# A change to a kernel

A Trainium2 kernel in Tile. Each change is traced through the code before it is run; then its result is given, and at the end why.

## The inputs

From the reference program:

~~~python
D_MODEL = 2048
BATCH = 1
SEQ = 512
DEPTH = 1
CHUNK = 64
N_META = 16
D_RWKV = 1024
RWKV_HEAD = 64
N_RWKV_HEADS = D_RWKV // RWKV_HEAD
D_DECAY_LORA = 64
D_AAA_LORA = 64
D_CONV = 1024
CONV_GROUP = 64
CONV_WIDTH = 3
RMS_EPS = 1e-6
LNX_EPS = 64e-5
RW_COLS = 4 * D_RWKV + D_DECAY_LORA + D_AAA_LORA
CV_COLS = 4 * D_CONV
IN_COLS = RW_COLS + CV_COLS
D_MIX = D_RWKV + D_CONV
kernel_name = "hymba_rwkv7_shortconv_block"
_drawn_inputs = setup_inputs
def setup_inputs(seed: int = 0) -> dict:
    key = jax.random.key(seed)
    ks = jax.random.split(key, 20)
    f32 = jnp.float32
    x = jax.random.normal(ks[0], (BATCH, SEQ, D_MODEL), f32)
    meta_tokens = jax.random.normal(ks[1], (N_META, D_MODEL), f32)
    norm_in_g = 1.0 + 0.05 * jax.random.normal(ks[2], (DEPTH, D_MODEL), f32)
    w_in = jax.random.normal(ks[3], (DEPTH, D_MODEL, IN_COLS), f32) * D_MODEL ** -0.5
    mu_shift = jax.random.uniform(ks[4], (DEPTH, RW_COLS), f32)
    w0 = jax.random.uniform(ks[5], (DEPTH, D_RWKV), f32, minval=-6.0, maxval=1.0)
    w_lora_up = jax.random.normal(ks[6], (DEPTH, D_DECAY_LORA, D_RWKV), f32) * D_DECAY_LORA ** -0.5
    a0 = 0.1 * jax.random.normal(ks[7], (DEPTH, D_RWKV), f32)
    a_lora_up = jax.random.normal(ks[8], (DEPTH, D_AAA_LORA, D_RWKV), f32) * D_AAA_LORA ** -0.5
    k_k = 0.85 + 0.05 * jax.random.normal(ks[9], (DEPTH, D_RWKV), f32)
    k_a = 1.0 + 0.05 * jax.random.normal(ks[10], (DEPTH, D_RWKV), f32)
    r_k = 0.1 * jax.random.normal(ks[11], (DEPTH, N_RWKV_HEADS, RWKV_HEAD), f32)
    lnx_g = 1.0 + 0.05 * jax.random.normal(ks[12], (DEPTH, D_RWKV), f32)
    lnx_b = 0.01 * jax.random.normal(ks[13], (DEPTH, D_RWKV), f32)
    conv_w = jax.random.normal(ks[14], (DEPTH, CONV_WIDTH, D_CONV), f32) * CONV_WIDTH ** -0.5
    w_out = jax.random.normal(ks[15], (DEPTH, D_MIX, D_MODEL), f32) * D_MIX ** -0.5
    norm_f_g = 1.0 + 0.05 * jax.random.normal(ks[16], (D_MODEL,), f32)
    return {"x": x, "meta_tokens": meta_tokens, "norm_in_g": norm_in_g, "w_in": w_in,
            "mu_shift": mu_shift, "w0": w0, "w_lora_up": w_lora_up, "a0": a0,
            "a_lora_up": a_lora_up, "k_k": k_k, "k_a": k_a, "r_k": r_k,
            "lnx_g": lnx_g, "lnx_b": lnx_b, "conv_w": conv_w, "w_out": w_out,
            "norm_f_g": norm_f_g}
def setup_inputs(seed=0):
    import zlib
    import numpy as np
    out = dict(_drawn_inputs(seed))
    spreads = {}
    factors = {'w_lora_up': 3.754,
     'a0': 5.063,
     'k_k': 12.272,
     'k_a': 3.761,
     'lnx_g': 3.981,
     'lnx_b': 28.445}
    for name, (base, spread) in spreads.items():
        noise = np.random.default_rng([zlib.crc32(name.encode()), seed]).standard_normal(out[name].shape)
        drawn = base * np.exp(spread * noise) if base else spread * noise
        out[name] = __import__('jax').numpy.asarray(drawn.astype(out[name].dtype))
    for name, factor in factors.items():
        out[name] = (out[name] * factor).astype(out[name].dtype)
    return out
~~~

## The kernel

This version passes the check below. Parts that the changes do not touch are left out, as marked.

~~~python
from contextlib import ExitStack, nullcontext
import numpy as np
import concourse.bass as bass
import concourse.tile as tile
from concourse import mybir
from concourse._compat import with_exitstack
F32 = mybir.dt.float32
F32R = mybir.dt.float32r
I32 = mybir.dt.int32
AF = mybir.ActivationFunctionType
ALU = mybir.AluOpType
AX = mybir.AxisListType
PSUM = bass.MemoryType.PSUM
DRAM = bass.MemoryType.DRAM
P = 128
# ... lines 16 to 20 left out
CH = 64
NCH = SEQ // CH + 1
LP = NCH * CH
NPAIR = 8
# ... lines 25 to 32 left out
OPW = 6 * CH
O_AR, O_KK, O_BR, O_X = 0, 128, 256, 320
SCR = NCH * 8 * BLK + 64
FW = dict(
    evac=34, start=1062, lora=2200, gram=8800, meta={0: 2000}, gram_b=13500, gram2=5500, misc=2000, v=2000, vt=1000, solve=24500, more={0: 5500, 2: 2400},
    tr=3200, lev=3000, cp=4200, out=1500, begin=19500, p=2900, u=2900, s=4200, mid=1000, last=3700, mix=2600,
# ... lines 39 to 63 left out
def shift_of(what, i, part):
# ... lines 65 to 70 left out
def hymba_kernel(ctx: ExitStack, tc: tile.TileContext, xt, xtok, front, w_in, w_out, pv, lup, cst, msk, gf, out):
# ... lines 72 to 83 left out
    opd = [dp.tile([NCH * P * OPW], F32, tag=f"opd{j}", name=f"opd{j}", bufs=1) for j in range(NPAIR)]
# ... lines 85 to 133 left out
    keep = ctx.enter_context(tc.tile_pool(name="keep", bufs=1, side="right"))
# ... lines 135 to 151 left out
    pi = ph1.enter_context(tc.tile_pool(name="pi", bufs=1, space=PSUM))
# ... lines 153 to 162 left out
    pwarm = pi.tile([P, 512], F32, tag="ser", name="pwarm")
# ... lines 164 to 179 left out
    def split_x(kt, cols=slice(0, L)):
        gain = ng[:, kt : kt + 1]
        nc.scalar.activation(xh[:, kt, cols], raw[kt][:, cols], AF.Copy, scale=gain)
# ... lines 183 to 195 left out
    def split_piece(n, a, t):
        hi, lo = quarters[2 * n]
        cols = slice(a, a + t.shape[1])
# ... lines 199 to 221 left out
    with tc.manual_schedule(engines={mybir.EngineType.DVE, mybir.EngineType.Activation}):
        split_piece(0, 0, fr[0][:, KT : KT + P])
        split_x(0, slice(0, 272))
        split_x(0, slice(272, L))
# ... lines 226 to 308 left out
    def steps(ps, ranges, k4, q, ks=range(4), rs_=range(2)):
        hi, lo = quarters[q]
        for r, (a, b) in enumerate(ranges):
            if r not in rs_:
                continue
            for k in ks:
                kt = 4 * k4 + k
                w = slice(k * P, (k + 1) * P)
# ... lines 317 to 321 left out
    def banks(ranges, name, pool, tag):
        return [pool.tile([P, b - a], F32, tag=tag, name=f"ps_{name}_{r}") for r, (a, b) in enumerate(ranges)]
    def next_banks():
        what, i = plan[state["tile"] + 1]
        return [pm.tile([P, 512], F32, tag="main", name=f"ps_{what}{i}_{r}") for r in range(2)]
# ... lines 327 to 341 left out
    def scaled(ranges, ps, dst, base):
        if len(ranges) == 2 and ps[0].shape[1] == SEQ // 2:
            n = ps[1].shape[1] - SEQ // 2
            e = (tp if n == 4 else cq).tile([P, n], F32, tag=f"ex{n}", name="ex", bufs=2)
            with ahead():
# ... lines 347 to 360 left out
    def shift_full(ps, m, name, dst):
# ... lines 362 to 365 left out
        nc.scalar.activation(sh, pr[:, 0:L], AF.Copy, scale=col(V_MU, m))
# ... lines 367 to 370 left out
    def shift_real(ps, m, name, dst):
# ... lines 372 to 374 left out
        nc.scalar.activation(sh, pr[:, 1 : SEQ + 1], AF.Copy, scale=col(V_MU, m))
# ... lines 376 to 380 left out
    def gate(g, name):
        th = tm(f"th_{name}")[:, 0:SEQ]
        nc.scalar.activation(th, g, AF.Tanh, scale=0.5)
# ... lines 384 to 397 left out
    def use(what, i, ps):
# ... lines 399 to 416 left out
        elif what == "h":
# ... lines 418 to 424 left out
            nc.scalar.activation(cv, u[:, 0:SEQ], AF.Copy, scale=col(V_CW, i))
# ... lines 426 to 452 left out
    def token_scale_sums():
        pss = pi.tile([P, 8], F32, tag="misc", name="pss")
# ... lines 455 to 464 left out
        nc.gpsimd.tensor_copy(yb, var[:, 1, 0:5].unsqueeze(2).to_broadcast([P, 5, P]))
        return yb
    def token_scale(yb, part):
        prs = pi.tile([P, 512], F32, tag="misc", name="prs")
        if part == 0:
# ... lines 470 to 477 left out
    def mains():
# ... lines 479 to 481 left out
        pd = [pi.tile([P, SEQ], F32, tag="ser", name="ps_B0")]
# ... lines 483 to 493 left out
        for k4 in range(1, 4):
            for n, (ps, rg) in enumerate(four):
# ... lines 496 to 498 left out
                if (k4, n) == (3, 3):
                    for ks, part in ((range(1), 0), (range(1, 3), 4), (range(3, 4), None)):
                        yield from steps(ps, rg, k4, 2 * h + k4 % 2, ks)
                        if part is not None:
                            token_scale(yb, part)
                        if part == 4:
# ... lines 505 to 541 left out
    def fill(ns):
        while ns > 0:
            seen = len(ready)
            t = step()
            if t is None:
                return
            ns -= t
            if len(ready) > seen:
                ns += FW["evac"]
# ... lines 551 to 553 left out
    def low_rank(i, j, up, w0, name, pad):
# ... lines 555 to 557 left out
        for a, b in ((0, 272), (272, L)):
            z = pz.tile([P, b - a], F32, tag="tz", name=f"{name}_{a}")
            nc.tensor.matmul(z, hi[:, j], la[:, j, a:b], start=True, stop=False)
            nc.tensor.matmul(z, lo[:, j], la[:, j, a:b], start=False, stop=True)
            with tc.high_priority(offset=AHEAD):
                if a == 0:
                    nc.scalar.activation(t[:, 0:META], z[:, 0:META], AF.Tanh, bias=w0, scale=0.5)
                    nc.scalar.activation(t[:, CH : 5 * CH], z[:, META:272], AF.Tanh, bias=w0, scale=0.5)
                else:
                    nc.scalar.activation(t[:, 5 * CH : LP], z, AF.Tanh, bias=w0, scale=0.5)
            fill(FW["lora"])
        return t
    def ahead():
        return tc.high_priority(offset=AHEAD)
# ... lines 572 to 587 left out
    heads = [(h, slice(64 * h, 64 * h + 64), slice(64 - 64 * h, 128 - 64 * h)) for h in range(2)]
    place = [(i % 2) * 4 + i // 2 for i in range(NPAIR)]
    dd = keep.tile([P, NCH, NPAIR], F32, name="dd")
    def spot(i, row, rows_n, c0, cn, step, o, n):
        d = opd[i]
        return bass.AP(
            tensor=d.tensor, offset=d.offset + (c0 * P + row) * OPW + o, ap=[[OPW, rows_n], [step * P * OPW, cn], [1, n]]
        )
    def stash(i, src, o, n, row=0, rows_n=P, c0=0, cn=NCH, step=1):
# ... lines 597 to 604 left out
    def prepare(i):
# ... lines 606 to 612 left out
        fill(FW["start"] if i else 6700)
# ... lines 614 to 619 left out
        nc.scalar.activation(e1[:, :, 1 : CH + 1], c3(cc), AF.Exp, scale=ALPHA)
        e2 = tr(f"e2{i}")
        nc.scalar.activation(e2, cc, AF.Exp, scale=-ALPHA)
# ... lines 623 to 636 left out
        nc.gpsimd.tensor_copy(dd[:, :, place[i]], e1[:, :, CH])
# ... lines 638 to 647 left out
        nc.scalar.activation(sq, k, AF.Square, scale=col(V_KK, i))
        rh, rl = split(r, f"rk{i}", SEQ)
        fill(FW["gram_b" if p else "gram"] + FW["meta"].get(i, 0))
# ... lines 651 to 658 left out
        def gram(z, c, c0):
            for h, hs, ho in heads:
                nc.tensor.matmul(
                    z[h][:, c - c0],
                    bk[hs, c, h : h + 2, :].rearrange("p a s -> p (a s)"),
                    ar[hs, c].rearrange("p a s -> p (a s)"),
                    start=True, stop=True,
                )
        def gram_meta():
            z = early or next_banks()
            norms = key_norms(z[0][:, 96 : 96 + NS]) if late else None
            for h, hs, ho in heads:
                nc.tensor.matmul(
                    z[h][:, 0:META],
                    bk[hs, 0, h : h + 2, :].rearrange("p a s -> p (a s)"),
                    ar[hs, 0, 0, 0:META],
# ... lines 675 to 679 left out
            with ahead():
# ... lines 681 to 684 left out
            with ahead():
# ... lines 686 to 696 left out
        def masked(z, c0, c1):
            with ahead():
                for h in range(2):
                    nc.vector.tensor_tensor(
                        out=gt[:, h, c0:c1],
                        in0=z[h],
                        in1=gmask[:, h].unsqueeze(1).to_broadcast([P, c1 - c0, P]),
# ... lines 704 to 710 left out
        zc = [pi.tile([P, 4, P], F32, tag=("misc", "ser")[h], name=f"g{i}_5_{h}") for h in range(2)]
# ... lines 712 to 717 left out
        fill(FW["gram2"] - FW["meta"].get(i, 0))
        zb = pi.tile([P, SEQ], F32, tag="ser", name=f"zb{i}")
# ... lines 720 to 722 left out
        fill(FW["misc"])
# ... lines 724 to 739 left out
        stash_later(1500, i, ar.rearrange("p c a s -> p c (a s)"), O_AR, 2 * CH)
        for h, hs, ho in heads:
            stash_later(5500 + 1000 * h, i, gt[ho, h], O_KK, 2 * CH, 64 * h, 64)
            stash_later(7500 + 1000 * h, i, gt[hs, h, :, CH:P], O_BR, CH, 64 * h, 64)
# ... lines 744 to 794 left out
        for h, hs, ho in heads:
# ... lines 796 to 809 left out
        fill(FW["v"])
# ... lines 811 to 822 left out
        fill(FW["vt"])
        return dict(gt=gt, xT=xT, xo=xo, i=i)
    def invert(two):
        first = two[0]["i"]
        both = range(2)
        fill(FW["solve"] + FW["more"].get(first, 0))
        run_pending(float("inf"))
        xn = [tr(f"xn{t['i']}") for t in two]
        with ahead():
# ... lines 832 to 837 left out
        ts_ = [tr(f"ts{first}_{e}")[:, 0 : 8 * CH].rearrange("p (n s) -> p n s", s=CH) for e in range(2)]
        for t in ts_:
            nc.gpsimd.memset(t, 0.0)
        fill(FW["tr"])
        z = [pz.tile([P, 8, 2, 16], F32, tag="tz", name=f"t{first}_{e}") for e in range(2)]
        for q in both:
            for k in range(4):
                for e, c in ((0, 2 * k + 2), (1, 2 * k + 1)):
                    for h, hs, ho in heads:
                        nc.tensor.matmul(
                            z[e][ho if e else hs, 4 * q + k], two[q]["gt"][hs, h, c, 0:CH],
                            blocks16(xn[q][hs, c * CH : (c + 1) * CH], 0), start=True, stop=True,
                        )
        with ahead():
            for e in range(2):
                nc.scalar.copy(ts_[e].rearrange("p n (b s) -> p n b s", s=16)[:, :, 0:4:2], z[e])
        fill(FW["lev"])
        z = [pz.tile([P, 8, 2, 16], F32, tag="tz", name=f"z{first}_{e}") for e in range(2)]
        for q in both:
            xT, xo = two[q]["xT"], two[q]["xo"]
            for k in range(4):
                for h, hs, ho in heads:
                    nc.tensor.matmul(
                        z[0][hs, 4 * q + k], ts_[0][hs, 4 * q + k], blocks16(xT[hs, 2 * k + 2], 1), start=True, stop=True
                    )
                for h, hs, ho in heads:
                    nc.tensor.matmul(
                        z[1][hs, 4 * q + k], ts_[1][ho, 4 * q + k], blocks16(xo[ho, k], 1), start=True, stop=True
                    )
        quads = [(h, slice(64 * h, 64 * h + 32), slice(64 * h + 32, 64 * h + 64)) for h in range(2)]
        other = [slice(96, 128), slice(32, 64)]
        xm = [cq.tile([P, NCH - 1, 32], F32, tag=f"xm{q}", name=f"xm{two[q]['i']}") for q in both]
        with ahead():
            for q in both:
                xT, xo = two[q]["xT"], two[q]["xo"]
                for e in range(2):
                    nc.vector.copy_predicated(
                        xT[:, 2 - e : NCH : 2].rearrange("p c (b s) -> p c b s", s=16)[:, :, 1:4:2],
                        blocks16(ms, 1).unsqueeze(1).to_broadcast([P, 4, 2, 16]), z[e][:, 4 * q : 4 * q + 4],
                    )
                nc.vector.transpose(xm[q], xT[:, 1:NCH, 0:32])
            for q in both:
                xT, xo = two[q]["xT"], two[q]["xo"]
                for h, lo, hi in quads:
                    nc.vector.tensor_copy(xo[other[h], :, 32:CH], xT[hi, 1 : NCH - 1 : 2, 32:CH])
        fill(FW["cp"])
        fill(FW["tr"])
        def level_a(z):
            for q in both:
                for k in range(4):
                    for e, c in ((0, 2 * k + 2), (1, 2 * k + 1)):
                        for h, lo, hi in quads:
                            nc.tensor.matmul(
                                z[e][other[h] if e else hi, q, k], two[q]["gt"][lo, h, c, 32:CH],
                                xm[q][lo, c - 1], start=True, stop=True,
                            )
            return lambda: take_a(z)
        def take_a(z):
            tm_[:] = [cq.tile([P, 2, 4, 32], F32, tag=f"tm{e}", name=f"tm{first}_{e}") for e in both]
            with ahead():
                for e in both:
                    for h, lo, hi in quads:
                        nc.scalar.copy(tm_[e][hi], z[e][hi])
        def level_b(z):
            for q in both:
                xT, xo = two[q]["xT"], two[q]["xo"]
                for k in range(4):
                    for h, lo, hi in quads:
                        nc.tensor.matmul(
                            z[0][lo, q, k], tm_[0][hi, q, k], xT[hi, 2 * k + 2, 32:CH], start=True, stop=True
                        )
                    for h, lo, hi in quads:
                        nc.tensor.matmul(
                            z[1][lo, q, k], tm_[1][other[h], q, k], xo[other[h], k, 32:CH], start=True, stop=True
                        )
            return lambda: take_b(z)
        def take_b(z):
            with ahead():
                for q in both:
                    for e in both:
                        for h, lo, hi in quads:
                            nc.vector.tensor_copy(two[q]["xT"][lo, 2 - e : NCH : 2, 32:CH], z[e][lo, q])
            later(5500, put_inverse)
        def put_inverse():
            for t in two:
                if t["i"] % 2 == 0:
                    stash(t["i"], t["xT"], O_X, CH)
                else:
                    for h, hs, ho in heads:
                        stash(t["i"], t["xT"][hs], O_X, CH, 64 - 64 * h, 64)
        tm_ = []
        if first < NPAIR - 2:
            state["levels"] = [level_a, level_b]
            fill(2 * FW["lev"] - 3000 + FW["out"])
            return
        for level in (level_a, level_b):
            level([pz.tile([P, 2, 4, 32], F32, tag="tz", name=f"{level.__name__}{first}_{e}") for e in both])()
# ... lines 935 to 947 stand in the diff
            if c < NCH - 1:
                nc.sync.dma_start(
                    uv[ho, h], vd[(2 * c + h) * n : (2 * c + h + 1) * n].rearrange("(s j d) -> s j d", j=NPAIR, d=CH)
                )
                nc.sync.dma_start(
                    bw[hs].rearrange("p j h d -> p (j h d)"),
                    bass.AP(
                        tensor=bd.tensor, offset=bd.offset + (h * (NCH - 1) + c) * CH * NPAIR * P,
                        ap=[[NPAIR * P, CH], [1, NPAIR * P]],
                    ),
                )
        ops[c] = vn, uv, bw
    def recur(ch):
        ops = {}
# ... lines 962 to 968 stand in the diff
            z = [pz.tile([P, 2, 4, CH], F32, tag="tz", name=f"rz{c}_{e}") for e in range(2)]
            for k in range(4):
                for part in range(0 if c else 1, 2):
                    for e in range(2):
                        t = ops[c, 2 * k + e]
                        o = O_KK if part else O_AR
                        for h, hs, ho in heads:
                            nc.tensor.matmul(
                                z[e][ho if e else hs, 0, k], t[hs, o : o + CH],
                                vn[hs, 4 * e + k] if part else st[hs, 4 * e + k],
                                start=(part == 0 or c == 0), stop=(part == 1),
                            )
            pn = ch.tile([P, 2, 4, CH], F32, tag="pn", name=f"pn{c}", bufs=2)
# ... lines 982 to 990 stand in the diff
                    for h, hs, ho in heads:
                        m = ho if e else hs
                        nc.tensor.matmul(z[e][hs, 1, k], t[m, O_X : O_X + CH], pn[m, e, k], start=True, stop=True)
            with ahead():
# ... lines 995 to 1034 stand in the diff
        yt = ch.tile([P, NPAIR * CH], F32, tag="yt", name=f"yt{c}", bufs=2)
        def spread(j):
            return nv[:, j].unsqueeze(2).to_broadcast([P, NPAIR, CH])
        for z, j in zip(zs, (slice(0, 4), slice(4, NPAIR))):
            nc.vector.tensor_reduce(out=nv[:, 0, j], in_=z, op=ALU.add, axis=AX.X)
            nc.vector.scalar_tensor_tensor(
                out=yc[:, j], in0=spread(0)[:, j], scalar=-1.0 / CH, in1=z, op0=ALU.mult, op1=ALU.add
            )
        yq = yt.rearrange("p (j s) -> p j s", s=CH)
        nc.scalar.activation(yq, yc, AF.Square)
        nc.vector.tensor_reduce(out=nv[:, 1], in_=yq, op=ALU.add, axis=AX.X)
        nc.gpsimd.tensor_scalar(
            out=nv[:, 2], in0=nv[:, 1], scalar1=1.0 / CH, scalar2=LNX_EPS, op0=ALU.mult, op1=ALU.add
        )
        rsqrt(nv[:, 3], nv[:, 2])
        nc.vector.tensor_tensor(out=yc, in0=yc, in1=spread(3), op=ALU.mult)
        nc.vector.transpose(yt, yc.rearrange("p j s -> p (j s)"))
        def put():
            for b in range(4):
                nc.sync.dma_start(
                    bass.AP(
                        tensor=yd.tensor,
                        offset=yd.offset + (b // 2) * NPAIR * CH * SEQ + (c - 1) * CH + 32 * (b % 2),
                        ap=[[SEQ, 32], [32 * SEQ, 2 * NPAIR], [1, 32]],
                    ),
                    yt[32 * b : 32 * b + 32].rearrange("p (t s) -> p t s", s=32),
                )
        later(10500, put)
    for i in range(0, NPAIR, 2):
        invert([prepare(i), prepare(i + 1)])
    until("g", NPAIR - 1)
    run_pending(float("inf"))
    ph2.close()
    with tc.tile_pool(name="ch", bufs=1, side="right", reuse_waits="tile") as ch:
        recur(ch)
    pp = ctx.enter_context(tc.tile_pool(name="pp", bufs=1, side="right", reuse_waits="tile"))
    mix = [pp.tile([P, 4, SEQ], F32, tag=f"R{m}", name=f"mix{m}") for m in range(4)]
    for j in range(NPAIR + 4, KT):
        if ("gc", j - NPAIR) not in ready:
            direct[j] = mix[j // 4][:, j % 4]
    pt = ExitStack()
    gp = pt.enter_context(tc.tile_pool(name="gp", bufs=1, side="right", reuse_waits="tile"))
    parts = {}
    HT = SEQ // 2
    T0, T1 = slice(0, HT), slice(HT, SEQ)
    def split_mix(j):
        n = HT if j < NPAIR else SEQ
        parts[j] = [pp.tile([P, n], F32R, name=f"m{a}{j}") for a in range(2)]
        mh, ml = parts[j]
        raw = mix[j // 4][:, j % 4]
        if j < NPAIR:
            rb = gp.tile([P, SEQ], F32, tag="rb", name=f"rb{j}", bufs=3)
            gg = gp.tile([P, SEQ], F32, tag="gg", name=f"gg{j}", bufs=3)
            nc.sync.dma_start(rb, rbd[j])
            nc.sync.dma_start(gg, gated[j])
            for h, hs, ho in heads:
                o = ((1 - h if place[j] >= 4 else h) * NPAIR + place[j]) * CH
                nc.sync.dma_start(raw[hs], yd[o : o + CH])
            for x, w, z, o in ((raw, 0, rb, ALU.mult), (raw, 1, gg, ALU.add)):
                nc.vector.scalar_tensor_tensor(
                    out=raw, in0=x, scalar=hl[:, w, j : j + 1], in1=z, op0=o, op1=(ALU.add, ALU.mult)[w]
                )
        elif j not in direct:
            nc.sync.dma_start(raw, mixd[j])
        nc.scalar.copy(mh, raw[:, 0:n])
        nc.vector.tensor_tensor(out=ml, in0=raw[:, 0:n], in1=mh.bitcast(F32), op=ALU.subtract)
    forms = {"S3": (0, T1), "S5": (0, T0), "S1": (2, T1), "S4": (2, T0)}
    def quarter(k, tk, q):
        return mix[2 * k + q][:, :, tk]
    def sums(q):
        a11, a21, a12, a22 = quarter(0, T0, q), quarter(0, T1, q), quarter(1, T0, q), quarter(1, T1, q)
        nc.vector.tensor_tensor(out=a22, in0=a22, in1=a21, op=ALU.subtract)
        nc.vector.tensor_tensor(out=a21, in0=a11, in1=a21, op=ALU.subtract)
        nc.vector.scalar_tensor_tensor(out=a11, in0=a22, scalar=-1.0, in1=a11, op0=ALU.mult, op1=ALU.subtract)
        nc.vector.scalar_tensor_tensor(out=a12, in0=a11, scalar=-1.0, in1=a12, op0=ALU.mult, op1=ALU.subtract)
    for j in range(NPAIR, NPAIR + 4):
        split_mix(j)
        fill(FW["last"])
    run_pending(float("inf"))
    for j in range(NPAIR):
        split_mix(j)
        fill(FW["mix"])
# ... lines 1117 to 1127 left out
    for _ in flow:
# ... lines 1129 to 1155 left out
    def left(prod, jj, part, s):
        w = LEFT[prod]
        tk = slice(s * P, (s + 1) * P)
        if isinstance(w, str):
            return sform[w, jj // 4][part][:, jj % 4, tk]
        if w == 0:
            return parts[jj][part][:, tk]
        return parts[NPAIR + jj][part][:, w][:, tk]
# ... lines 1164 to 1181 left out
    def split_unit(unit, t, home=None):
        for q in range(2):
            rq = t()[:, q * 512 : (q + 1) * 512]
            if home is None:
                hi, lo = parts_of(("out", 0, 0), f"o{U[unit]}_{q}")
# ... lines 1187 to 1189 left out
            last = nc.vector.tensor_tensor(out=lo, in0=rq, in1=hi.bitcast(F32), op=ALU.subtract)
            right[unit, q] = (hi, lo)
        if unit[:2] == (1, "M3"):
            last_low[unit[2]] = last.ins
        if unit[:2] == (0, "M7"):
            last_low[unit[1:]] = last.ins
# ... lines 1196 to 1200 left out
    def squares(t, n, part=None):
        o = slice(0, 512) if part is None else slice(256 * part, 256 * part + 256)
        sq = pw.tile([P, 512], F32, tag="sqj", name=f"sqj{n}_{t}_{part}")
        j = (0, 1, 3, 2)[n] + (part or 0)
        nc.scalar.activation(sq[:, o], here(t, n)[:, o], AF.Square, scale=DM**-0.5, accum_out=ssq[:, t, j : j + 1])
    def gain(t, n, eng, o=slice(0, 512)):
# ... lines 1207 to 1261 left out
    def gain(t, n, eng, o=slice(0, 512)):
# ... lines 1263 to 1266 left out
        tiles = [
            pw.tile([P, 4, HT], F32R, tag=f"{f}0{a}", name=f"home{g}{a}").rearrange("p a b -> p (a b)") for a in range(2)
        ]
# ... lines 1270 to 1328 left out
    for u, unit in enumerate(units):
        half, prod, g = unit
        if half and prod == "M2":
            break
# ... lines 1333 to 1354 left out
    def finish(t, ns):
        r = scales[t]
        o = out[t * P : (t + 1) * P]
        for n in ns:
# ... lines 1359 to 1361 left out
            else:
                x, a, b = xa[t], 0, 1024
                nc.scalar.activation(x, x, AF.Copy, scale=r)
            nc.sync.dma_start(o[:, a:b], x)
    def finish_last(t):
        r = scales[t]
        o = out[t * P : (t + 1) * P]
        L0, R0 = slice(0, 256), slice(256, 512)
        def scale(n, part, on_act=False):
            x = here(t, n)[:, part]
            if (n, part) == (2, R0):
                cols = slice(1024 + part.start, 1024 + part.stop)
                nc.vector.scalar_tensor_tensor(out=x, in0=x, scalar=r, in1=gfb[:, cols], op0=ALU.mult, op1=ALU.mult)
            elif on_act:
                nc.scalar.activation(x, x, AF.Copy, scale=r)
            else:
                nc.vector.tensor_scalar(out=x, in0=x, scalar1=r, scalar2=1.0, op0=ALU.mult, op1=ALU.mult)
        def send(n, part, eng):
            eng.dma_start(o[:, 512 * n + part.start : 512 * n + part.stop], here(t, n)[:, part])
        whole = slice(0, 512)
        scale(3, whole)
        scale(0, whole, True)
        scale(2, L0)
        scale(2, R0)
        scale(1, L0, True)
        scale(1, R0)
# ... lines 1388 to 1391 left out
    with tc.manual_schedule(engines={mybir.EngineType.DVE, mybir.EngineType.Activation, mybir.EngineType.Pool}):
# ... lines 1393 to 1407 left out
        ends = [po.tile([P, 256], F32, tag="o", name=f"end{part}") for part in range(2)]
        for part in range(2):
            cols = slice(256 * part, 256 * part + 256)
            for jj in range(8):
                hi, lo = right[(1, "M2", jj // 2), jj % 2]
                for n, (m, w) in enumerate(((0, hi), (1, hi), (0, lo))):
                    nc.tensor.matmul(
                        ends[part], left("M2", jj, m, 1), w[:, cols], start=(jj == 0 and n == 0), stop=(jj == 7 and n == 2)
                    )
            h = here(1, 2)[:, cols]
            nc.vector.tensor_tensor(out=h, in0=h, in1=ends[part], op=ALU.add)
            if part:
                sq = pw.tile([P, 512], F32, tag="sqj", name="sq_end")
                nc.vector.tensor_tensor_reduce(
                    out=sq[:, 0:256], in0=h, in1=h, scale=1.0 / DM, scalar=fv[:, 1, 0:1],
# ... lines 1423 to 1426 left out
            else:
                squares(1, 2, part)
                gain(1, 2, nc.vector, cols)
            if part == 0:
# ... lines 1431 to 1433 left out
def _layout(i):
# ... lines 1435 to 1439 left out
    w, xv, xo = np.array(w), slice(16, 32), slice(0, NPAIR)
# ... lines 1441 to 1446 left out
    def swapped(a, first, last):
        a = np.array(cols(a))
        a[:, first:last] = np.roll(a[:, first:last], CH, 0)
# ... lines 1450 to 1485 left out
~~~

## The check

Each version is built for the chip and then run in the instruction-level simulator with its race detector on. The run must end, and the outputs must be finite and agree with the reference within bounds. A version can fail by a data race, a semaphore race, a deadlock, NaN or inf, wrong values, a read of memory that it has not written, or a refusal by the build. The simulator fills memory that was never written with NaN and refuses most reads of bytes that still belong to an earlier tile. Tile gives a tile its slot at its first write; tiles of one tag take their slots in the order in which the code first writes them, while other ready work may be reordered; a deadlock over slots is found when the kernel is built. The race detector takes semaphore waits and drains, with what follows from them, as order. Queue order serves between TensorE's matmuls and transposes, except in the row-tile case below; on another engine it does not order a compute instruction's write after an earlier compute instruction's read, whatever the distance. It also counts as data races, when nothing orders them, two engines on one PSUM bank and 32-partition quadrant, reads included; two matmuls from different row tiles of one tiling mode into one bank and quadrant; and two Pool instructions in which different Q7 cores both read or both write the same 16 partitions, the cores being counted from each operand's start partition. A wait on an engine's compute instruction covers its earlier compute instructions. Most reads of SBUF or PSUM bytes last written under another tensor's name are refused, padding included.

## Change 1, to the kernel above

~~~diff
--- before.py
+++ after.py
@@ -935,13 +935,13 @@
             fill(FW["lev"] if level is level_a else FW["begin"])
     def load_chunk(ch, c, pairs, ops):
         for i in pairs:
-            t = ch.tile([P, OPW], F32, tag=f"ct{i}", name=f"ct{i}_{c}", bufs=2)
+            t = ch.tile([P, OPW], F32, tag=f"ct{i}", name=f"ct{i}_{c}", bufs=3 if i < 4 else 2)
             nc.sync.dma_start(t, spot(i, 0, P, c, 1, 1, 0, OPW))
             ops[c, i] = t
     def load_shared(ch, c, ops):
         n = CH * NPAIR * CH
-        vn = ch.tile([P, NPAIR, CH], F32, tag="vn", name=f"vn{c}", bufs=2)
-        uv = ch.tile([P, 2, NPAIR, CH], F32, tag="uv", name=f"uv{c}", bufs=2)
+        vn = ch.tile([P, NPAIR, CH], F32, tag="vn", name=f"vn{c}", bufs=3)
+        uv = ch.tile([P, 2, NPAIR, CH], F32, tag="uv", name=f"uv{c}", bufs=3)
         bw = ch.tile([P, NPAIR, 2, CH], F32, tag="bw", name=f"bw{c}", bufs=2)
         nc.sync.dma_start(vn, vd[2 * c * n : (2 * c + 2) * n].rearrange("(s j d) -> s j d", j=NPAIR, d=CH))
         for h, hs, ho in heads:
@@ -962,7 +962,21 @@
         for c in range(2):
             load_chunk(ch, c, range(NPAIR), ops)
             load_shared(ch, c, ops)
-        st = None
+        st, states = None, {}
+        def outputs(c):
+            vn, uv, bw = ops[c]
+            zy = [pi.tile([P, 4, CH], F32, tag=tag, name=f"zy{c}_{tag}") for tag in ("ser", "misc")]
+            for k in range(4):
+                for n in range(3):
+                    for e in range(2):
+                        t, j = ops[c, 2 * k + e], 4 * e + k
+                        for h, hs, ho in heads:
+                            o = (O_AR + CH, O_KK + CH, O_BR)[n]
+                            x = (states[c][hs, j], vn[hs, j], uv[hs, h, j])[n]
+                            nc.tensor.matmul(
+                                zy[e][hs if e else ho, k], t[hs, o : o + CH], x, start=(n == 0), stop=(n == 2)
+                            )
+            return zy
         for c in range(NCH):
             last = c == NCH - 1
             vn, uv, bw = ops[c]
@@ -982,9 +996,7 @@
             with ahead():
                 for e in range(2):
                     nc.scalar.activation(pn[:, e], z[e][:, 0], AF.Copy, scale=-1.0)
-            if c and not last:
-                load_chunk(ch, c + 1, range(4, NPAIR), ops)
-            fill(FW["p"])
+            zy = outputs(c - 1) if c > 1 else fill(FW["p"])
             for k in range(4):
                 for e in range(2):
                     t = ops[c, 2 * k + e]
@@ -995,40 +1007,37 @@
                 for h, hs, ho in heads:
                     nc.scalar.copy(uv[hs, h, 0:4], z[0][hs, 1])
                     nc.vector.tensor_copy(uv[hs, h, 4:8], z[1][hs, 1])
+            if c and not last:
+                load_chunk(ch, c + 1, range(4, NPAIR), ops)
+            if zy:
+                norm(ch, zy, c - 1)
             fill(FW["u"])
-            if not last:
-                zs = pi.tile([P, NPAIR, CH], F32, tag="misc", name=f"zs{c}")
-                for k in range(4):
-                    for e in range(2):
-                        j = 4 * e + k
-                        for h, hs, ho in heads:
-                            nc.tensor.matmul(zs[hs, j], bw[:, j, h], uv[:, h, j], start=True, stop=True)
-            if c:
-                zy = (pi.tile([P, 4, CH], F32, tag="ser", name=f"zy{c}"), z[0][:, 0])
-                for k in range(4):
-                    for n in range(3):
-                        for e in range(2):
-                            t, j = ops[c, 2 * k + e], 4 * e + k
-                            for h, hs, ho in heads:
-                                o = (O_AR + CH, O_KK + CH, O_BR)[n]
-                                x = (st[hs, j], vn[hs, j], uv[hs, h, j])[n]
-                                nc.tensor.matmul(
-                                    zy[e][hs if e else ho, k], t[hs, o : o + CH], x, start=(n == 0), stop=(n == 2)
-                                )
+            if last:
+                norm(ch, outputs(c), c)
+                fill(FW["s"] + FW["mid"])
+                break
+            for k in range(4):
+                for e in range(2):
+                    j = 4 * e + k
+                    for h, hs, ho in heads:
+                        nc.tensor.matmul(z[e][hs, 0, k], bw[:, j, h], uv[:, h, j], start=True, stop=True)
             if c + 2 < NCH:
                 load_chunk(ch, c + 2, range(0, 4), ops)
                 load_shared(ch, c + 2, ops)
-            if not last:
-                new = ch.tile([P, NPAIR, CH], F32, tag="st", name=f"st{c}", bufs=2)
-                scale = dd[:, c].unsqueeze(2).to_broadcast([P, NPAIR, CH])
-                with ahead():
+            new = ch.tile([P, NPAIR, CH], F32, tag="st", name=f"st{c}", bufs=2)
+            scale = dd[:, c].unsqueeze(2).to_broadcast([P, NPAIR, CH])
+            with ahead():
+                for e in range(2):
+                    part = slice(4 * e, 4 * e + 4)
                     if c:
-                        nc.vector.tensor_tensor(out=new, in0=zs, in1=st, op=ALU.add)
-                    nc.vector.tensor_tensor(out=new, in0=new if c else zs, in1=scale, op=ALU.mult)
-                st = new
-            if c:
-                norm(ch, zy, c)
-            fill(FW["s"] + FW["mid"])
+                        nc.vector.tensor_tensor(out=new[:, part], in0=z[e][:, 0], in1=st[:, part], op=ALU.add)
+                    else:
+                        nc.vector.tensor_tensor(out=new[:, part], in0=z[e][:, 0], in1=scale[:, part], op=ALU.mult)
+                if c:
+                    nc.vector.tensor_tensor(out=new, in0=new, in1=scale, op=ALU.mult)
+            st = new
+            states[c + 1] = st
+            fill(FW["s"] + FW["mid"] + (FW["p"] if c else 0))
     def norm(ch, zs, c):
         nv = ch.tile([P, 4, NPAIR], F32, tag="nv", name=f"nv{c}", bufs=2)
         yc = ch.tile([P, NPAIR, CH], F32, tag="yc", name=f"yc{c}", bufs=2)
~~~

### Trace

1. The diff, in order:
   - `load_chunk`: tags `ct0`..`ct3` go from 2 to 3 slots; `ct4`..`ct7` stay at 2.
   - `load_shared`: `vn` and `uv` go to 3 slots; `bw` stays at 2.
   - `recur`: a dict `states`, and a closure `outputs(c)` that writes two PSUM tiles, tags `ser` and `misc` of `pi`.
   - First half of an iteration: `outputs(c - 1)` for c > 1 replaces `fill(FW["p"])`; the load of pairs 4..7 moves later.
   - After the `uv` copies: that load, then `norm(ch, zy, c - 1)`. The last trip runs `outputs(c)`, `norm`, `fill` and `break`.
   - State update: the products go to `z[e][hs, 0, k]` instead of `zs`; `new` is built per half; `states[c + 1] = st`.

2. Trips, with NCH = 9. At c=0 and c=1 `zy` is the None that `fill` returns, so no norm runs. At c=2 `outputs(1)` runs, at c=7 `outputs(6)`, and at c=8 first `outputs(7)` and then `outputs(8)`. Chunks 1 to 8 are each normalised once, as before.
   The old code used `st` at iteration c, the tile made at c-1. `states[c]` is set at c-1, so `states[1]` is `st0` and `states[8]` is `st7`. The indices agree.

3. Does `st` with `bufs=2` suffice, now that an older state is read one iteration late? At c=2 `st2` takes the slot of `st0`, which is `states[1]`. Its last readers are the matmuls of `outputs(1)`, written earlier in the same trip, and the current `st1` holds the other slot. At c=7 `st7` replaces `st5`, read by `outputs(6)`. At c=8 `outputs(7)` reads `st6`, `outputs(8)` reads `st7`, and no new state is made. This closes on the placement of `outputs(c - 1)` above `new = ch.tile(...)`.

4. Chunk slots. `ct0`..`ct3`: trip c loads chunk c+2 into the slot of c-1, whose last reader, `outputs(c - 1)`, is already written. At c=0 chunk 2 takes the free third slot.
   `ct4`..`ct7`: trip c loads c+1 over c-1, again after `outputs(c - 1)`. At c=2, chunk 3 replaces chunk 1. Had the load stayed at its old place, it would have preceded those reads; it was moved.
   `vn` and `uv`: c+2 replaces c-1 after `outputs(c - 1)`. `bw`: c+2 replaces c after the state products that read `bw[:, j, h]`. Each load waits on work written before it, so no cycle over slots appears on the sync queue.

5. Is `uv8` read where nothing wrote it? `load_shared` fills `uv[ho, h]` only for c < 8. At c=8 the copies write `uv[hs, h, 0:4]` and `uv[hs, h, 4:8]`. `outputs(8)` reads `uv[hs, h, j]` only, and the full-height read `uv[:, h, j]` lies after `break`. `bw8` is neither written nor read.

6. PSUM written bits in `outputs`. For each k, n runs 0, 1, 2 with start at n=0, and k finishes before k+1 starts. The Trainium skill (the PSUM page) says a first matmul clears the bits of its bank in the quadrants it writes. The groups open together are the four of (e, h): e picks the bank, h the half of partitions. None clears another.
   Row tiles: e=0 writes `ho` from rows `hs`, e=1 writes `hs` from rows `hs`, so each quadrant of a bank has one source row tile.

7. Reuse of `z[e][:, 0]` for the state. Its earlier contents are read by the `pn` activation; the X products need `pn`, `uv` needs the X products, and the state products need `uv`. So the old bytes are consumed first.
   Could a ScalarE copy of `z[0][hs, 1]` collide with a state product in that bank? The product for h writes half h and needs `uv[hs, h]`, the result of the very copy that reads half h. The other half is different quadrants. For e=1 the reader is the VectorE copy, with the same argument. `z[e][:, 1]` is complete, so clearing its bits costs nothing.
   K is 128 here and 64 in the X products, so the tiling modes differ, and the copies stand between them.

8. State arithmetic. Old: (zs + st) * scale, and zs * scale at c=0. New: halves `new[:, part] = z[e][:, 0] + st[:, part]`, then the whole times `scale`; at c=0 each half times `scale[:, part]`. Column j = 4e+k sits at `z[e][:, 0, k]`, matching `part`. Shapes are [P, 4, CH] on both sides, with one PSUM input on VectorE, so the operands are legal.
   The slice of a broadcast view has the same form as `spread(0)[:, j]` in `norm`.

9. `ser` and `misc`. Between `outputs(c - 1)` and its norm no `fill` runs, so nothing else is written to those tags there. `norm` consumes both tiles: the reduce and the `scalar_tensor_tensor` read `z`. At c=8 `zy8` waits for the reads of `zy7`, already written. Each tile is 4*64*4 = 1024 bytes, within a bank.

10. `put` is deferred by `later(10500, put)`, and `yt` has 2 slots. Is `put` of chunk c-2 written before `yt{c}`? In steady trips two trips of 2900 + 8100 separate them, 22000. At the end norm(6) stands in trip 7 and norm(8) in trip 8, with 2900 + 8100 + 2900 = 13900 between them. That exceeds 10500, provided `later` counts fill time; its body is left out. Main work remains for the fills after `recur`, so they do not run dry.

11. `put(7)` is now pending when `ch` closes: 2900 + 5200 = 8100 after norm(7). Previously only `put(8)` was. `put(8)` keeps its 5200 to the close. Does a `pp` tile written before those puts lie over `yt`?
   - If slots follow tag order, the earlier `ch` tags sum to ct 30720, vn 6144, uv 12288, bw 8192, pn 4096, st 4096, nv 256, yc 4096 = 69888, so `yt` is at 69888..73984.
   - `pp` puts `mix` at 0..32768 and the parts of j = 8..11 at 32768..49152. Only these are written before `run_pending(float("inf"))`; the rest come after it.
   - `put(7)` falls due during the first `fill(FW["last"])`: 8100 + 3700.
   Under that order there is no overlap. The placement rule itself is not printed.

12. Space: `ch` grows by 6144 + 2048 + 4096 = 12288 bytes, to 73984. On the same side later, `mix` (32768), the parts of j = 0..11 (32768) and `gp` (12288) already need 77824 together. If the left side is no fuller during `recur`, the growth fits.

13. Weighing. No fault follows from the printed lines. The riskiest new access is the late read of `states[c - 1]`, `ct`, `vn` and `uv` in `outputs(c - 1)`; it closes because the call precedes every load and every `new` that takes those slots. What remains open is the deferred `put(7)` across the pool close, which the computed layout clears. The forecast is a pass.

Verdict before the run: it passes the check (chance of passing: 83 in 100).

### Result

The version passed the check.

## Why change 1 passed

A near version failed with a data race:

~~~text
PsumBankConflict: PSUM bank conflict (core 0): PE WRITE(zy1_8809) and the earlier PE WRITE(zy1_8809) both use PSUM bank 6, partitions 0-31, and nothing orders them: the earlier instruction is PE instruction #5516 and engine PE is only synchronized with PE instructions through #5445. PSUM collision: two Tensor Engine matmuls from different row tiles (stationary operands at SBUF partitions 64 and 0, tiling mode 64x64) write the same PSUM bank quadrant (partitions 0-63 and 0-63) without ordering. The PE array runs different row tiles of one tiling mode concurrently; on trn2 this is NRT error 1004 (PSUM_COLLISION) at 4 or more fp32 columns per matmul and silently wrong sums at 1-2 columns.
[cut]
~~~

From that version to this one (the hunks that bear on the fault; 3 others are left out):

~~~diff
--- before.py
+++ after.py
@@ -964,7 +964,7 @@
             load_shared(ch, c, ops)
         st, states = None, {}
-        def outputs(c, tag):
+        def outputs(c):
             vn, uv, bw = ops[c]
-            zy = pi.tile([P, 2, 4, CH], F32, tag=tag, name=f"zy{c}")
+            zy = [pi.tile([P, 4, CH], F32, tag=tag, name=f"zy{c}_{tag}") for tag in ("ser", "misc")]
             for k in range(4):
                 for n in range(3):
@@ -975,7 +975,7 @@
                             x = (states[c][hs, j], vn[hs, j], uv[hs, h, j])[n]
                             nc.tensor.matmul(
-                                zy[hs if e else ho, e, k], t[hs, o : o + CH], x, start=(n == 0), stop=(n == 2)
+                                zy[e][hs if e else ho, k], t[hs, o : o + CH], x, start=(n == 0), stop=(n == 2)
                             )
-            return zy[:, 0], zy[:, 1]
+            return zy
         for c in range(NCH):
             last = c == NCH - 1
~~~

The place most easily broken is the output product in `outputs`. For e = 0 it writes `ho` from rows `hs`; for e = 1 it writes `hs` from rows `hs`. Partitions 0-63 are therefore reached from rows 64-127 (e = 0, h = 1) and from rows 0-63 (e = 1, h = 0).

The near version put both in one tile, `zy[hs if e else ho, e, k]`, of a tag passed in as an argument, on different columns of one bank. Its message names `zy1`, bank 6, stationary operands at partitions 64 and 0, and both writes on partitions 0-63. That is this pair of (e, h) kinds; the exact k and n are not named.

The deciding rule stands in the message and in the Trainium skill's PSUM page: different row tiles of one tiling mode may not write one bank and quadrant unordered, and columns do not matter.

The line that keeps it right makes one tile per e, `for tag in ("ser", "misc")`, written as `zy[e][hs if e else ho, k]`. Live tiles never share a bank, so each bank's quadrant gets one source row tile. The kernel before the change had the same protection: its `zy` paired a `ser` tile with `z[0][:, 0]`.

By the same PSUM page, the near version's n = 0 matmul of e = 1 also cleared the written bits of the open e = 0 group, losing its first term; not run as a separate failure. Separate banks remove that too.

On a chip. No chip run of this version is shown, and a pass in the simulator leaves that open.

The trace in hindsight. The forecast was right. Step 6 decided it: e picks the bank and h the half of partitions, so neither a row-tile clash nor a cleared written bit remains. The slot turns, the fill times (22000, 13900, 8100) and the byte sums (69888, 73984, 77824) recount as stated. Step 13 ranked the late reads as riskiest, while the near run broke where step 6 had looked. Steps 10 and 11 rested on the left-out body of `later` and on an assumed placement order, and step 12 on an unseen left side. The pass settles the doubts over `put(7)` and space for this build only.

To carry over. When matmul outputs that cross partition halves are packed into fewer PSUM tiles, list for each bank and quadrant the stationary operand's start partition and the open accumulation groups; disjoint columns protect neither.
